# A change to a kernel

A Trainium2 kernel in raw Bass for eight cores. Each change is traced through the code before it is run; then its result is given, and at the end why.

## The inputs

From the reference program:

~~~python
D_MODEL = 1024
BATCH = 1
SEQ = 1024
DEPTH = 2
N_A_LAYERS = DEPTH // 2
N_B_LAYERS = DEPTH - N_A_LAYERS
PLE_DIM = 256
CONV_WIDTH = 31
CONV_EXPAND = 2
CONV_CH = CONV_EXPAND * D_MODEL
HEAD_DIM = 64
N_HEADS = D_MODEL // HEAD_DIM
ATTN_WIDTH = N_HEADS * HEAD_DIM
DILATION_GROUPS = ((128, 1), (512, 4), (2048, 16))
N_GROUPS = len(DILATION_GROUPS)
ROPE_THETA = 500000.0
ROPE_DIM = HEAD_DIM // 4
EPS = 1e-6
NEG_INF = -1e30
kernel_name = "yoco_conformer_dilated_hybrid"
_drawn_inputs = setup_inputs
def setup_inputs(seed: int = 0) -> dict:
    key = jax.random.key(seed)
    ks = jax.random.split(key, 20)
    f32 = jnp.float32
    def nrm(k, shape, fan_in):
        return jax.random.normal(k, shape, f32) * (fan_in ** -0.5)
    def gain(k, shape):
        return 1.0 + 0.02 * jax.random.normal(k, shape, f32)
    return {
        "x": jax.random.normal(ks[0], (BATCH, SEQ, D_MODEL), f32),
        "p": jax.random.normal(ks[1], (DEPTH, BATCH, SEQ, PLE_DIM), f32),
        "norm_g": gain(ks[2], (DEPTH, D_MODEL)),
        "w_in_a": nrm(ks[3], (N_A_LAYERS, D_MODEL, 3 * CONV_CH), D_MODEL),
        "conv_w": nrm(ks[4], (N_A_LAYERS, CONV_WIDTH, CONV_CH), CONV_WIDTH),
        "conv_b": 0.02 * jax.random.normal(ks[5], (N_A_LAYERS, CONV_CH), f32),
        "ln_g": gain(ks[6], (N_A_LAYERS, CONV_CH)),
        "ln_b": 0.02 * jax.random.normal(ks[7], (N_A_LAYERS, CONV_CH), f32),
        "w_out_a": nrm(ks[8], (N_A_LAYERS, CONV_CH, D_MODEL), CONV_CH),
        "kv_norm_g": gain(ks[9], (D_MODEL,)),
        "w_kv": nrm(ks[10], (D_MODEL, 2 * ATTN_WIDTH), D_MODEL),
        "k_norm_g": gain(ks[11], (HEAD_DIM,)),
        "w_in_b": nrm(ks[12], (N_B_LAYERS, D_MODEL, (N_GROUPS + 1) * ATTN_WIDTH), D_MODEL),
        "q_norm_g": gain(ks[13], (N_B_LAYERS, N_GROUPS, HEAD_DIM)),
        "w_out_b": nrm(ks[14], (N_B_LAYERS, ATTN_WIDTH, D_MODEL), ATTN_WIDTH),
        "ple_norm_g": gain(ks[15], (DEPTH, D_MODEL)),
        "w_ple_gate": nrm(ks[16], (DEPTH, D_MODEL, D_MODEL), D_MODEL),
        "w_ple_proj": nrm(ks[17], (DEPTH, PLE_DIM, D_MODEL), PLE_DIM),
    }
def setup_inputs(seed=0):
    import zlib
    import numpy as np
    out = dict(_drawn_inputs(seed))
    spreads = {}
    factors = {'norm_g': 6.3,
     'conv_b': 4.745,
     'ln_g': 8.0,
     'ln_b': 8.0,
     'kv_norm_g': 8.0,
     'k_norm_g': 8.0,
     'q_norm_g': 8.0,
     'ple_norm_g': 8.0}
    for name, (base, spread) in spreads.items():
        noise = np.random.default_rng([zlib.crc32(name.encode()), seed]).standard_normal(out[name].shape)
        drawn = base * np.exp(spread * noise) if base else spread * noise
        out[name] = __import__('jax').numpy.asarray(drawn.astype(out[name].dtype))
    for name, factor in factors.items():
        out[name] = (out[name] * factor).astype(out[name].dtype)
    return out
~~~

## The kernel

This version passes the check below. Parts that the changes do not touch are left out, as marked.

~~~python
from contextlib import ExitStack
import numpy as np
import concourse.bass as bass
from concourse import mybir
F32 = mybir.dt.float32
F32R = mybir.dt.float32r
BF16 = mybir.dt.bfloat16
ALU = mybir.AluOpType
ACT = mybir.ActivationFunctionType
AX = mybir.AxisListType
CORES = 8
P = 128
BANK = 512
D = 1024
S = 1024
CH = 2 * D
TAPS = 31
HEAD = 64
ROPE = HEAD // 4
PLE = 256
GROUPS = 3
# ... lines 22 to 31 left out
OWN = S // SPLIT
OTHER = NEAR // SPLIT
FAR = OWN - OTHER
NK = OWN + OTHER
# ... lines 36 to 41 left out
TOKENS = [(t, min(P, NK - t)) for t in range(0, NK, P)]
TILES = len(TOKENS)
# ... lines 44 to 67 left out
B_OUTA = 3 * CT
B_PROJ = B_OUTA + 2 * KT
B_GATE = B_PROJ + 2
B_V = B_GATE + KT
B_KQ = B_V + KT
# ... lines 73 to 79 left out
KQ = key_query_blocks()
AT_KQ = {b: B_KQ + n for n, b in enumerate(KQ)}
BLOCKS = B_KQ + len(KQ)
RAWS, PARTS = 3, 4
ACT_HI = list(range(3 * CT + 2 * LEAD)) + [AT_KQ[b] for b in KQ if b[0] == "q" or b[1] >= PARTS - 1]
POOL_HI = [n for n in range(BLOCKS) if n not in ACT_HI]
def with_key(n):
    before = KQ[n - PARTS - B_KQ] if n - PARTS >= B_KQ else ("k", 0)
    return before[1] if before[0] == "k" else before[2] + 3
HI_WITH_KEY = {m: [n for n in ACT_HI if B_KQ <= n <= AT_KQ["q", 1, 3] and with_key(n) == m] for m in range(PAIRS)}
# ... lines 90 to 105 left out
def build(nc, xT, xkT, p0T, p1T, vecs_in, w_in, w1_in, cs_in, qcs_in, qgain_in, ident_in, blk_in, mask_in, out):
    z_dram = nc.dram_tensor("z_dram", (CT * P, NK), F32, kind="Internal").ap()
    with ExitStack() as ctx:
        KB = 1024
        size = 207 * KB + 512
        ctx.enter_context(nc.sbuf_tensor("arena", [P, size], mybir.dt.uint8))
        base = nc.sbuf_base - size
        def at(name, shape, dt, off):
            n = int(np.prod(shape[1:])) * (2 if dt == BF16 else 4)
            assert off % 32 == 0 and off + n <= size, name
            return nc.alloc_sbuf_tensor_at(name, shape, dt, offset=base + off)
        ROW = NK * 4
        H_AT = 0
        U_AT = H_AT + KT * ROW
        Y_AT = U_AT + 64 * KB
        W_AT = Y_AT + CT * ROW
        T_AT = W_AT + (RAWS + 2 * PARTS) * 4 * KB
        H = at("H", [P, KT, NK], F32, H_AT)
        U = at("U", [P, 2 * KT, S], F32R, U_AT)
        UK = at("UK", [P, CT, NK], F32R, U_AT)
        Y = at("Y", [P, CT, NK], F32, Y_AT)
        YR = at("YR", [P, CT, NK], F32R, Y_AT)
# ... lines 128 to 132 left out
        def tail(name, shape, dt):
            off = cursor[0]
            n = int(np.prod(shape[1:])) * (2 if dt == BF16 else 4)
            cursor[0] = off + -(-n // 32) * 32
            return at(name, shape, dt, off)
# ... lines 138 to 145 left out
        r_at = cursor[0]
        R = tail("R", [P, NK], F32)
        SIG = tail("SIG", [P, S], F32)
        u1_at = cursor[0]
        TMP = tail("TMP", [P, NK], F32)
        glu_at = cursor[0]
        GLU = tail("GLU", [P, NK], F32)
        masks = tail("masks", [P, MASKS], BF16)
        cos = tail("cos", [P, NK], F32)
        sin = tail("sin", [P, NK], F32)
        qcs = tail("qcs", [P, 2 * ROPE], F32)
        qgain = tail("qgain", [P, GROUPS * P], F32)
        u1_lo_at = cursor[0]
        p0 = tail("p0", [P, PK, NK], F32)
        p1 = tail("p1", [P, PK, P], F32)
        r6 = tail("r6", [P, 3, 2 * GROUPS], F32)
        small = tail("small", [P, 16], F32)
        r_tok = tail("r_tok", [P, TILES], F32)
        linv = tail("linv", [P, 2], F32)
        hroot = tail("hroot", [P, 2], F32)
        u1 = at("u1", [P, KT, P], F32, u1_at)
        u1_lo = at("u1_lo", [P, KT, P], F32R, u1_lo_at)
        sg = at("sg", [P, 3, P], F32, u1_lo_at + KT * P * 4)
        assert KT * P <= 2 * NK and (KT + 3) * P <= PK * NK
# ... lines 170 to 173 left out
        assert (KT + 3) * S <= CT * NK
        glu = at("glu", [P, 2, SPLIT, PAD + OWN], F32, H_AT)
        prod = at("prod", [P, 2, NK], F32, H_AT + 2 * SPLIT * (PAD + OWN) * 4)
        part = at("part", [P, 2, NK], F32, H_AT + 2 * SPLIT * (PAD + OWN) * 4 + 2 * ROW)
        sum_sq = at("sum_sq", [P, NK], F32, H_AT + 2 * SPLIT * (PAD + OWN) * 4 + 4 * ROW)
        assert 2 * SPLIT * (PAD + OWN) * 4 + 5 * ROW <= KT * ROW
# ... lines 180 to 182 left out
        U_FREE = U_AT + CT * ROW
        p_hi = at("p_hi", [P, PK, NK], F32R, U_FREE)
        p_lo = at("p_lo", [P, PK, NK], F32R, U_FREE + PK * ROW)
        pp = at("pp", [P, KT, NK], F32, Y_AT)
        V_hi = at("V_hi", [P, KT, NK], F32R, Y_AT)
        V_lo = at("V_lo", [P, KT, NK], F32R, Y_AT + KT * ROW)
        gsq = at("gsq", [P, NK], F32, U_FREE)
        keys = at("keys", [P, PAIRS, NK], F32, U_AT)
        v_many = at("v_many", [P, TILES - 1, D], F32, U_FREE)
        v_last = at("v_last", [P, 1, D], F32, U_AT + KT * ROW)
        u1_hi = at("u1_hi", [P, KT, P], F32R, U_AT + KT * ROW + 4 * KB)
        K_AT = U_AT + KT * ROW + 8 * KB
        raw_g, k_square, r_k, shuf, turned_k = (
            at(n, [P, NK], F32, K_AT + j * ROW)
            for j, n in enumerate(("raw_g", "k_square", "r_k", "shuf", "turned_k")))
        assert K_AT + 5 * ROW <= U_FREE
# ... lines 199 to 207 stand in the diff
        prob = at("prob", [P, 2, MASKS], F32, off); off += 2 * MASKS * 4
        probT = at("probT", [P, 2, TILES * P], F32, off); off += 2 * TILES * P * 4
        qT = at("qT", [P, 2, GROUPS, P], F32, off); off += 2 * GROUPS * P * 4
        otok = at("otok", [P, 2, P], F32, off); off += 2 * P * 4
        oT = at("oT", [P, PAIRS, P], F32, off); off += PAIRS * P * 4
        assert off <= W_AT
        h2 = at("h2", [P, D], F32, H_AT)
        h2_square = at("h2_square", [P, D], F32, H_AT + 4 * KB)
        hT = at("hT", [P, KT, P], F32, H_AT + 8 * KB)
        gate1 = at("gate1", [P, D], F32, H_AT + 12 * KB)
        res = at("res", [P, D], F32, H_AT + 16 * KB)
        psum = ctx.enter_context(nc.psum_tensor("psum", [P, 8 * BANK], F32))
        def bank(b, n=1):
            return psum[:, b * BANK:(b + n) * BANK]
        def halves(ap):
            return ap.rearrange("p (h n) -> p h n", h=2)
        def wide(b):
            return bank(b, 2)[:, 0:NK]
        GB, GA, GZ = bank(0, 2), bank(2, 2), bank(4, 2)
        Z_BANKS = (4, 0)
        RAW_B, RAW_A = bank(4, 2), bank(6, 2)
        CONV = (psum[:, 6 * BANK:6 * BANK + OWN], psum[:, 7 * BANK:7 * BANK + OTHER])
        ACC = [0, 6, 4]
        STAT = wide(2)
        E2 = wide(6)
        K_ACC = [ACC[0]] + [ACC[1 + m % 2] for m in range(1, PAIRS)]
        V_BANKS = [ACC[j] + h for j in range(3) for h in range(2)]
        QP = (bank(0), bank(6))
        SC = (psum[:, BANK:BANK + NEAR], psum[:, 2 * BANK:2 * BANK + G1W], psum[:, 3 * BANK:3 * BANK + G2W])
# ... lines 237 to 242 stand in the diff
        GATE1 = (bank(3), bank(7))
        def sem(name):
            return ctx.enter_context(nc.semaphore(name))
        w_in_s = [sem(f"w_in{s}") for s in range(RAWS)]
        w1_in_s = [sem(f"w1_in{s}") for s in range(SLOTS1)]
        w_hi_pool, w_hi_act, w_split, gemm_done, w1_used = (
            sem(s) for s in ("w_hi_pool", "w_hi_act", "w_split", "gemm_done", "w1_used"))
        x_in = [sem(f"x_in{k}") for k in range(KT)]
        gain_in, vecs_s, misc_in, consts, zero_set = sem("gain_in"), sem("vecs_s"), sem("misc_in"), sem("consts"), sem("zero_set")
        x_sq, x_sum, x_stat = sem("x_sq"), sem("x_sum"), sem("x_stat")
        raw_hi, raw_lo, raw_used, raw_b, raw_a, frame_used = (
            sem(s) for s in ("raw_hi", "raw_lo", "raw_used", "raw_b", "raw_a", "frame_used"))
        n_log, n_root, n_tmp, n_hi, n_lo = (sem(s) for s in ("n_log", "n_root", "n_tmp", "n_hi", "n_lo"))
        sig_ready, glu_ready, glu_pad, conv_step, y_ready = (
            sem(s) for s in ("sig_ready", "glu_ready", "glu_pad", "conv_step", "y_ready"))
        z_ready, z_stored = sem("z_ready"), sem("z_stored")
        sums_zero, part_first, prod_ready, part_add, sq_ready, sum_add, sq_add = (
            sem(s) for s in ("sums_zero", "part_first", "prod_ready", "part_add", "sq_ready", "sum_add", "sq_add"))
        ln_stat, mean_copied, ln_step, ln_log, ln_root, x_back, rope_in = (
            sem(s) for s in ("ln_stat", "mean_copied", "ln_step", "ln_log", "ln_root", "x_back", "rope_in"))
        z_back = [sem("z_back0"), sem("z_back1")]
        y_cent, y_norm, y_silu, yz_ready, yz_hi, yz_lo = (
            sem(s) for s in ("y_cent", "y_norm", "y_silu", "yz_ready", "yz_hi", "yz_lo"))
        h_mix, h_sq, h_sum, h_stat = sem("h_mix"), sem("h_sq"), sem("h_sum"), sem("h_stat")
        p_high, p_low, proj_part, pp_ready = sem("p_high"), sem("p_low"), sem("proj_part"), sem("pp_ready")
        gate_sig, gate_mul, h_gate, g_sq, g_sum, g_stat = (
            sem(s) for s in ("gate_sig", "gate_mul", "h_gate", "g_sq", "g_sum", "g_stat"))
        v_high, v_low, eps_row_set, r_turned, r_copied, k_eps = (
            sem(s) for s in ("v_high", "v_low", "eps_row_set", "r_turned", "r_copied", "k_eps"))
        v_acc, v_ready, u1_ready, u1_high, u1_low = (
            sem(s) for s in ("v_acc", "v_ready", "u1_ready", "u1_high", "u1_low"))
        k_gain, k_sq, k_stat, k_log, k_root, k_step, k_ready = (
            sem(s) for s in ("k_gain", "k_sq", "k_stat", "k_log", "k_root", "k_step", "k_ready"))
# ... lines 276 to 283 stand in the diff
            sem(s) for s in ("pt_ready", "pt_copied", "o_ready", "o_tok", "ot_ready", "ot_copied"))
        h2_ready, h2_turned, hT_ready, h2_sq, h2_log, h2_root, g1_sig, g1_mul, res_ready, out_done = (
            sem(s) for s in ("h2_ready", "h2_turned", "hT_ready", "h2_sq", "h2_log", "h2_root",
                             "g1_sig", "g1_mul", "res_ready", "out_done"))
        MISC = 7 * 16
        sq_buf = (GLU, SIG[:, 0:NK])
        gsq_buf = (GLU, gsq)
        scratch = (TMP[:, :], SIG[:, 0:NK])
        mean = SIG[:, 0:NK]
        eps_row = SIG[:, 0:NK]
        gained = (raw_g, TMP)
        def vec(col):
            return vecs[:, col:col + 1]
        def tap(par, j):
            back = TAPS - 1 - j
            near, far = PAD - back // 2, PAD - (back + 1) // 2
# ... lines 300 to 303 left out
        def pieces(ap):
            return ap[:, 0:OWN], ap[:, OWN:NK]
        def v_tile(t):
            return v_many[:, t, :] if t < TILES - 1 else v_last[:, 0, :]
        LOWEST = [[small[:, 4 * b + g:4 * b + g + 1] for g in range(GROUPS)] for b in range(2)]
# ... lines 309 to 312 left out
        def _(sp):
            for n in range(BLOCKS):
# ... lines 315 to 327 left out
                if n == PARTS:
# ... lines 329 to 331 left out
                    sp.dma_start(qcs[:, :], qcs_in).then_inc(misc_in, 16)
                    sp.dma_start(qgain[:, :], qgain_in).then_inc(misc_in, 16)
                    sp.dma_start(p0[:, :, :], p0T).then_inc(misc_in, 16)
                    sp.dma_start(p1[:, :, :], p1T).then_inc(misc_in, 16)
            for n in range(len(ORDER1)):
# ... lines 337 to 339 left out
                elif n < SLOTS1:
                    sp.wait_ge(gemm_done, BLOCKS)
# ... lines 342 to 345 left out
        def _(pool):
# ... lines 347 to 349 left out
            def split(n):
                pool.wait_ge(w_in_s[n % RAWS], (n // RAWS + 1) * 16)
                if n >= PARTS:
                    pool.wait_ge(gemm_done, n - PARTS + 1)
                pool.tensor_tensor(zero[:, 1:2], zero[:, 0:1], zero[:, 0:1], ALU.add)
# ... lines 355 to 365 left out
            def add_products(c, lo, hi):
                for k in range(lo, hi):
# ... lines 368 to 373 left out
                    pool.tensor_tensor(part[:, c % 2, :], part[:, c % 2, :], prod[:, g % 2, :],
                                       ALU.add).then_inc(part_add, 1)
            def add_channel(c):
# ... lines 377 to 379 left out
                pool.tensor_tensor(sum_y[:, :], sum_y[:, :], Y[:, c, :], ALU.add).then_inc(sum_add, 1)
# ... lines 381 to 383 left out
                pool.tensor_tensor(sum_sq[:, :], sum_sq[:, :], R[:, :], ALU.add).then_inc(sq_add, 1)
# ... lines 385 to 416 left out
            for k in range(PK):
                low(B_OUTA + PARTS + k)
                pool.tensor_tensor(zero[:, 1:2], zero[:, 0:1], zero[:, 0:1], ALU.add)
# ... lines 420 to 431 left out
        def _(pe):
            U_hi, U_lo = U[:, 0:KT, :], U[:, KT:2 * KT, :]
            UK_hi, UK_lo = UK[:, 0:KT, :], UK[:, KT:2 * KT, :]
            def whole(ap):
                return [(ap[:, h * BANK:(h + 1) * BANK], h * BANK, BANK) for h in range(2)]
            def slots(ap):
                return [(ap[:, 0:OWN], 0, OWN), (ap[:, S - OTHER:S], OWN, OTHER)]
            def dense(ap):
                return [(ap[:, 0:OWN], 0, OWN), (ap[:, OWN:NK], OWN, OTHER)]
            def product(acc, n, wk, x_hi, x_lo, cut, start, stop):
                cols = slice(wk * P, wk * P + P)
                parts = ((W_hi, x_hi), (W_hi, x_lo), (W_lo, x_hi))
                for j, (w, x) in enumerate(parts):
                    for xs, to, n_cols in cut(x):
                        last = pe.matmul(acc[:, to:to + n_cols], w[:, n % PARTS, cols], xs,
                                         start=start and j == 0, stop=stop and j == 2)
                return last
            def gemm(n, acc, hi, lo, cut, start=True, stop=True, ready=None, shift=0, each=None):
                pe.wait_ge(w_split, n + 1)
                for k in range(KT):
                    if ready is not None:
                        pe.wait_ge(ready[0], ready[1] + k + 1)
                    last = product(acc, n, k, hi[:, k + shift, :], lo[:, k + shift, :], cut,
# ... lines 455 to 458 left out
            def add_stat(lhsT, squares, acc, start, stop, signal):
                n = squares.shape[-1]
                for lo, hi in ((0, BANK), (BANK, n)):
                    last = pe.matmul(acc[:, lo:hi], lhsT, squares[:, lo:hi], start=start, stop=stop,
# ... lines 463 to 470 left out
            for n, k in steps:
# ... lines 472 to 474 left out
                if k == KT - 1:
                    last.then_inc(gemm_done, 1)
# ... lines 477 to 481 left out
            for n, k in steps:
# ... lines 483 to 486 left out
                if k == KT - 1:
                    last.then_inc(gemm_done, 1)
            def z_gemm(n, acc):
                gemm(n, acc, U_hi, U_lo, slots, each=frame_used if n == Z_LAST[-1] else None).then_inc(gemm_done, 1)
            for c in range(1, CT):
                if c > 1:
                    pe.wait_ge(sig_ready, c)
                    gemm(AT0["b", c], GB, U_hi, U_lo, whole).then_inc(gemm_done, 1)
                    pe.wait_ge(glu_ready, c)
                    gemm(AT0["a", c], GA, U_hi, U_lo, whole).then_inc(gemm_done, 1)
# ... lines 497 to 511 left out
            for k in range(CT):
                pe.wait_ge(yz_lo, k + 1)
                for m in range(LEAD):
# ... lines 515 to 522 left out
                    if tile % KT == KT - 1:
                        last.then_inc(gemm_done, 1)
            for m in range(LEAD, KT):
                pe.wait_ge(h_mix, m - LEAD + 1)
                n, acc = B_OUTA + 2 * m, bank(ACC[m % 3], 2)
                gemm(n, acc, UK, YR, dense, stop=False).then_inc(gemm_done, 1)
                gemm(n + 1, acc, UK, YR, dense, start=False, shift=KT).then_inc(gemm_done, 1)
            pe.wait_ge(p_low, PK)
            for m in range(KT):
# ... lines 532 to 539 left out
                n, acc = B_PROJ + m // 4, bank(ACC[use % 3], 2)
                pe.wait_ge(w_split, n + 1)
                for k in range(PK):
                    last = product(acc, n, m % 4 * PK + k, p_hi[:, k, :], p_lo[:, k, :], dense, k == 0, k == PK - 1)
                last.then_inc(gemm_done if m % 4 == 3 else proj_part, 1)
            for m in range(KT):
# ... lines 546 to 550 left out
                gemm(B_GATE + m, bank(ACC[use % 3], 2), UK_hi, UK_lo, dense,
                     ready=(n_lo, KT) if m == 0 else None).then_inc(gemm_done, 1)
            for half in range(2):
                for kb in range(KT // 2):
                    n = B_V + half * (KT // 2) + kb
                    pe.wait_ge(w_split, n + 1)
                    for t, (t0, tn) in enumerate(TOKENS):
                        if kb == 0:
                            pe.wait_ge(*((v_ready, t + 1) if half else (gate_sig, KT - 2 + t // 2)))
                        for kk in range(2):
                            k = kb * 2 + kk
                            if half == 0 and t == 0:
                                pe.wait_ge(v_low, k + 1)
                            cols = slice(kk * BANK, (kk + 1) * BANK)
# ... lines 565 to 567 left out
                        if t == TILES - 1:
                            last.then_inc(gemm_done, 1)
                        elif kb == KT // 2 - 1:
                            last.then_inc(v_acc, 1)
                    if half == 0 and kb == 0:
                        pe.wait_ge(g_sum, KT)
                        add_stat(ones_d[:, :], R[:, :], STAT, True, True, g_stat)
                    if half == 0 and kb == KT // 2 - 2:
                        pe.wait_ge(n_root, 3)
                        pe.wait_ge(misc_in, MISC)
                        for t, (t0, tn) in enumerate(TOKENS):
                            last = pe.transpose(bank(2, 2)[0:tn, t * P:(t + 1) * P], R[:, t0:t0 + tn], ident[:, :])
                        last.then_inc(r_turned, 1)
            def key_stat(m):
                pe.wait_ge(k_eps, m + 1)
                if m:
                    pe.wait_ge(k_root, m)
                else:
# ... lines 586 to 591 stand in the diff
                    for kk in range(2):
                        k = j * 2 + kk
                        cols = slice(kk * BANK, (kk + 1) * BANK)
                        for i, (x, w) in enumerate(((u1_hi, W_hi), (u1_lo, W_hi), (u1_hi, W_lo))):
                            last = pe.matmul(QP[pair % 2], x[:, k, :], w[:, n % PARTS, cols],
                                             start=k == 0 and i == 0, stop=k == KT - 1 and i == 2)
                    last.then_inc(gemm_done, 1)
            for m in range(PAIRS):
                if m >= 3:
                    pe.wait_ge(k_sq, m - 1)
                else:
                    pe.wait_ge(v_ready, TILES + V_BANKS.index(K_ACC[m]) + 2)
                gemm(AT_KQ["k", m], bank(K_ACC[m], 2), V_hi, V_lo, dense).then_inc(gemm_done, 1)
                if m:
                    key_stat(m - 1)
                if ("q", 0, m - 2) in AT_KQ:
                    if m == 2:
                        pe.wait_ge(u1_low, 1)
                        pe.wait_ge(k_sq, 1)
                    project(0, m - 2, m - 1)
# ... lines 612 to 619 stand in the diff
            def scores(s):
                pair, hh = s // 2, s % 2
                rows = slice(hh * HEAD, (hh + 1) * HEAD)
                k_rows = keys[rows, pair, :]
                for g, ks in enumerate((k_rows[:, FAR:NK], k_rows[:, MID:OWN], k_rows[:, 0:OWN])):
                    if s:
                        pe.wait_ge(sc_masked, (s - 1) * GROUPS + g + 1)
                    pe.matmul(SC[g], qT[rows, pair % 2, g, :], ks, start=True, stop=True,
                              skip_group_check=True).then_inc(sc_ready, 1)
            def turn_probs(s):
                pe.wait_ge(p_sum, s + 1)
                if s:
                    pe.wait_ge(pt_copied, s)
                else:
                    pe.wait_ge(hq_ready, 1)
                for t, (t0, tn) in enumerate(TOKENS):
# ... lines 636 to 638 left out
            def weigh_values(s):
# ... lines 640 to 644 left out
                for t, (t0, tn) in enumerate(TOKENS):
                    last = pe.matmul(PVO[s % 2], probT[0:tn, s % 2, t * P:(t + 1) * P],
                                     v_tile(t)[0:tn, s * HEAD:(s + 1) * HEAD], start=t == 0, stop=t == TILES - 1,
# ... lines 648 to 654 left out
            def by_rows(x, n, accs, start, stop, parts=(0, 1)):
                loaded(n)
                for h in parts:
                    last = pe.matmul(accs[h], x, W1[:, n % SLOTS1, h * BANK:(h + 1) * BANK], start=start, stop=stop,
# ... lines 659 to 672 left out
            for s in range(HEADS):
# ... lines 674 to 692 left out
                for k, half in EARLY_OUT.get(s, ()):
                    project_out(k, (half,))
# ... lines 695 to 705 left out
            for k in range(PK):
                by_rows(p1[:, k, :], AT1["proj", k], (EMB[:, 0:BANK], EMB[:, BANK:2 * BANK]), k == 0, k == PK - 1)
# ... lines 708 to 715 left out
        def _(act):
            for k in range(0, KT, 2):
                act.dma_start(XF[:, k, :], xT[:, k, :]).then_inc(x_in[k], 16)
            def weights_hi(n):
                act.wait_ge(w_in_s[n % RAWS], (n // RAWS + 1) * 16)
                if n >= PARTS:
                    act.wait_ge(gemm_done, n - PARTS + 1)
                assert n in ACT_HI
                act.activation(W_hi[:, n % PARTS, :], W_raw[:, n % RAWS, :], ACT.Copy).then_inc(w_hi_act, 1)
            act.wait_ge(consts, 5)
            act.activation(warm[:, :], eps_d[:, 0:1], ACT.Copy)
            def raw_high(k):
                act.wait_ge(x_in[k], 16)
                act.activation(U[:, k, :], XF[:, k, :], ACT.Copy, scale=vec(V_NORM + k)).then_inc(raw_hi, 1)
# ... lines 730 to 757 left out
            def norm_hi(instance, k, dst, src):
                act.wait_ge(n_tmp, instance * KT + k + 1)
                act.activation(dst[:, k, :], src, ACT.Copy).then_inc(n_hi, 1)
            def frame_hi(k0, k1):
                for k in range(k0, k1):
                    if k < KT - 1:
                        act.wait_ge(raw_used, k + 1)
                    else:
                        act.wait_ge(gemm_done, 2)
# ... lines 767 to 774 left out
            def side_products(c, lo, hi):
                for k in range(lo, hi):
# ... lines 777 to 779 left out
                    for src, dst in zip(tap(c % 2, k), pieces(prod[:, g % 2, :])):
                        act.activation(dst, src, ACT.Copy, scale=vec(V_CW + c * TAPS + k)).then_inc(prod_ready, 1)
# ... lines 782 to 786 left out
            def z_out(n, acc):
                c = ORDER0[n][1]
                act.wait_ge(gemm_done, n + 1)
                if c:
                    act.wait_ge(z_stored, c * 16)
                act.activation(TMP[:, :], acc[:, 0:NK], ACT.Silu).then_inc(z_ready, 1)
# ... lines 793 to 812 left out
            for c in range(1, CT):
                n = AT0["b", c]
                act.wait_ge(gemm_done, n + 1)
# ... lines 816 to 845 left out
            act.activation(mean, STAT, ACT.Copy).then_inc(mean_copied, 1)
# ... lines 847 to 855 left out
            def ln_hi(c):
                act.wait_ge(yz_ready, c + 1)
                tiles = -(-(c + 1) * NK // S)
                if tiles < KT:
                    act.wait_ge(frame_used, tiles)
                else:
                    act.wait_ge(gemm_done, B_OUTA)
                act.activation(UK[:, c, :], Y[:, c, :], ACT.Copy).then_inc(yz_hi, 1)
# ... lines 864 to 886 left out
            def proj_copy(m):
                if m % 4 == 3:
                    act.wait_ge(gemm_done, B_PROJ + m // 4 + 1)
                else:
                    act.wait_ge(proj_part, m - m // 4 + 1)
                act.activation(pp[:, m, :], wide(ACC[(KT + m) % 3]), ACT.Copy).then_inc(pp_ready, 1)
# ... lines 893 to 901 left out
            def values_hi(m):
                act.activation(V_hi[:, m, :], H[:, m, :], ACT.Copy, scale=vec(V_KV + m)).then_inc(v_high, 1)
            for m in range(KT):
                act.wait_ge(gemm_done, B_GATE + m + 1)
                if m:
                    act.wait_ge(gate_mul, m)
                act.activation(SIG[:, 0:NK], wide(ACC[(2 * KT + m) % 3]), ACT.Sigmoid).then_inc(gate_sig, 1)
# ... lines 909 to 918 left out
            act.activation(r_tok[:, :], bank(2, 2)[:, 0:TILES * P:P], ACT.Copy).then_inc(r_copied, 1)
            act.wait_ge(r_copied, 1)
            for half in range(2):
                if half:
                    act.wait_ge(u1_ready, KT)
                    act.activation(u1_hi[:, :, :], u1[:, :, :], ACT.Copy).then_inc(u1_high, 1)
                for t, (t0, tn) in enumerate(TOKENS):
                    if t < TILES - 1:
                        act.wait_ge(v_acc, half * (TILES - 1) + t + 1)
                    else:
                        act.wait_ge(gemm_done, B_V + (half + 1) * (KT // 2))
                    act.activation(v_tile(t)[0:tn, half * BANK:(half + 1) * BANK], bank(V_BANKS[t])[0:tn, :],
                                   ACT.Copy, scale=r_tok[0:tn, t:t + 1]).then_inc(v_ready, 1)
            def query(pair):
                acc = QP[pair % 2]
                act.wait_ge(gemm_done, AT_KQ["q", pair, 3] + 1)
                if pair:
                    act.wait_ge(q_sum, pair)
                act.activation(qsq[:, :], acc[:, 0:GROUPS * P], ACT.Square).then_inc(q_sq, 1)
# ... lines 938 to 946 stand in the diff
                    if n in ACT_HI:
                        weights_hi(n)
            def query_log(pair):
                act.wait_ge(q_sum, pair + 1)
                r = r6[:, pair % 3, :]
                act.activation(r, r, ACT.Ln, bias=eps_d[:, 1:2]).then_inc(q_log, 1)
            def query_exp(pair):
                act.wait_ge(q_log, pair + 1)
                r = r6[:, pair % 3, :]
                act.activation(r, r, ACT.Exp, scale=-0.5).then_inc(q_root, 1)
            def query_copy(pair):
                act.wait_ge(qt_ready, pair + 1)
                act.activation(qT[:, pair % 2, :, :].rearrange("p g n -> p (g n)"), QP[pair % 2][:, 0:GROUPS * P],
                               ACT.Copy).then_inc(qt_copied, 1)
            def exps(s):
                act.wait_ge(sc_masked, GROUPS * (s + 1))
# ... lines 963 to 967 left out
            def copy_turned(s):
                act.wait_ge(pt_ready, s + 1)
                act.activation(probT[:, s % 2, :], PT, ACT.Copy).then_inc(pt_copied, 1)
            def output_copy(pair):
                act.wait_ge(ot_ready, pair + 1)
                act.activation(oT[:, pair, :], OT, ACT.Copy).then_inc(ot_copied, 1)
            for m in range(PAIRS):
                acc = wide(K_ACC[m])
                act.wait_ge(gemm_done, AT_KQ["k", m] + 1)
                if m >= 2:
                    act.wait_ge(k_step, 4 * (m - 2) + 1)
                act.activation(gained[m % 2][:, :], acc, ACT.Copy, scale=vec(V_KG)).then_inc(k_gain, 1)
                if m:
                    act.wait_ge(k_stat, m)
                act.activation(k_square[:, :], acc, ACT.Square).then_inc(k_sq, 1)
# ... lines 983 to 997 left out
            act.activation(hq[:, :], bank(4, 2), ACT.Copy).then_inc(hq_ready, 1)
# ... lines 999 to 1018 left out
            for k in range(KT):
                act.activation(hT[:, k, :], H2_T[:, k * P:(k + 1) * P], ACT.Copy,
# ... lines 1021 to 1026 left out
            for h in range(2):
                act.activation(gate1[:, h * BANK:(h + 1) * BANK], GATE1[h], ACT.Sigmoid,
                               scale=hroot[:, 1:2]).then_inc(g1_sig, 1)
            for h in range(2):
                act.wait_ge(res_ready, h + 1)
                act.dma_start(out[:, h * BANK:(h + 1) * BANK], res[:, h * BANK:(h + 1) * BANK]).then_inc(out_done, 16)
            act.wait_ge(out_done, 32)
        @block.vector
        def _(dve):
# ... lines 1036 to 1038 left out
            dve.memset(eps_d[:, 1:2], EPS * HEAD).then_inc(consts, 1)
            dve.memset(eps_d[:, 2:3], EPS * EPS).then_inc(consts, 1)
            def norm(instance, src, root, gain, buf, hi, lo, between={}):
                dve.wait_ge(n_root, instance + 1)
                done = instance * KT
                def scaled(k):
                    if k >= 2:
                        dve.wait_ge(n_lo, done + k - 1)
                    dve.scalar_tensor_tensor(out=buf[k % 2], in0=src[:, k, :], scalar=vec(gain + k), in1=root,
                                             op0=ALU.mult, op1=ALU.mult).then_inc(n_tmp, 1)
# ... lines 1049 to 1060 left out
            def raw_low(k):
                dve.wait_ge(raw_hi, k + 1)
                dve.scalar_tensor_tensor(out=U[:, KT + k, :], in0=XF[:, k, :], scalar=vec(V_NORM + k),
                                         in1=U[:, k, :].bitcast(F32), op0=ALU.mult, op1=ALU.subtract).then_inc(raw_lo, 1)
            def raw_add(k):
# ... lines 1066 to 1068 left out
                dve.tensor_tensor(R0[:, :], R0[:, :], XS[:, (k - 1) % 4, :], ALU.add).then_inc(x_sum, 1)
# ... lines 1070 to 1084 left out
            def root_b():
                dve.wait_ge(gemm_done, 1)
                dve.tensor_tensor(SIG[:, :], RAW_B, R0[:, :], ALU.mult).then_inc(raw_b, 1)
            def root_a():
                dve.wait_ge(gemm_done, 2)
                dve.tensor_tensor(filled(0), halves(RAW_A), halves(R0[:, :]), ALU.mult).then_inc(raw_a, 1)
            def gate_first():
                dve.wait_ge(raw_a, 1)
                dve.wait_ge(sig_ready, 1)
                dve.tensor_tensor(filled(0), filled(0), halves(SIG[:, :]), ALU.mult).then_inc(glu_ready, 1)
# ... lines 1095 to 1099 left out
            def gate_linear(c):
                dve.wait_ge(gemm_done, AT0["a", c] + 1)
# ... lines 1102 to 1105 left out
                dve.tensor_tensor(filled(c % 2), halves(GA), halves(SIG[:, :]), ALU.mult).then_inc(glu_ready, 1)
            def convolve(c):
# ... lines 1108 to 1112 left out
                for t in range(MAIN):
                    j = SIDE + t
                    for h, (src, acc, first, last) in enumerate(zip(
# ... lines 1116 to 1118 left out
                        step = dve.scalar_tensor_tensor(out=acc if t < MAIN - 1 else last, in0=src,
                                                        scalar=vec(V_CW + c * TAPS + j), in1=acc if t else first,
                                                        op0=ALU.mult, op1=ALU.add)
# ... lines 1122 to 1132 left out
            def ln_norm(c):
                dve.wait_ge(y_cent, c + 1)
                dve.tensor_tensor(Y[:, c, :], Y[:, c, :], STAT, ALU.mult).then_inc(y_norm, 1)
            def ln_gate(c):
                dve.wait_ge(y_silu, c + 1)
                dve.wait_ge(z_back[c % 2], (c // 2 + 1) * 16)
                dve.tensor_tensor(Y[:, c, :], Y[:, c, :], z_buf[c % 2][:, :], ALU.mult).then_inc(yz_ready, 1)
# ... lines 1140 to 1152 left out
            def add_square(m, buf, squared, signal):
                dve.wait_ge(squared, m + 1)
                if m:
                    dve.wait_ge(signal, m)
                    dve.tensor_tensor(R[:, :], R[:, :], buf[m % 2][:, :], ALU.add).then_inc(signal, 1)
# ... lines 1158 to 1160 left out
            for m in range(KT):
                dve.wait_ge(gemm_done, B_OUTA + max(2 * m + 2, 2 * LEAD))
                dve.tensor_tensor(H[:, m, :], H[:, m, :], wide(ACC[m % 3]), ALU.add).then_inc(h_mix, 1)
# ... lines 1164 to 1166 left out
            def values_low(m):
                dve.wait_ge(v_high, m + 1)
                dve.scalar_tensor_tensor(out=V_lo[:, m, :], in0=H[:, m, :], scalar=vec(V_KV + m),
                                         in1=V_hi[:, m, :].bitcast(F32), op0=ALU.mult, op1=ALU.subtract).then_inc(v_low, 1)
            norm(1, H, R[:, :], V_PLE, scratch, UK[:, 0:KT, :], UK[:, KT:2 * KT, :])
            for m in range(KT):
# ... lines 1173 to 1176 left out
                dve.tensor_tensor(TMP[:, :], SIG[:, 0:NK], pp[:, m, :], ALU.mult).then_inc(gate_mul, 1)
                dve.wait_ge(gate_mul, m + 1)
                dve.tensor_tensor(H[:, m, :], H[:, m, :], TMP[:, :], ALU.add).then_inc(h_gate, 1)
                if m:
                    add_square(m - 1, gsq_buf, g_sq, g_sum)
                    values_low(m - 1)
            add_square(KT - 1, gsq_buf, g_sq, g_sum)
            values_low(KT - 1)
            dve.wait_ge(n_root, 3)
            for k in range(KT):
                dve.scalar_tensor_tensor(out=u1[:, k, :], in0=queries(H[:, k, :]), scalar=vec(V_NORM + KT + k),
                                         in1=queries(R[:, :]), op0=ALU.mult, op1=ALU.mult).then_inc(u1_ready, 1)
            dve.wait_ge(u1_high, 1)
            dve.tensor_tensor(u1_lo[:, :, :], u1[:, :, :], u1_hi[:, :, :].bitcast(F32), ALU.subtract).then_inc(u1_low, 1)
            dve.wait_ge(misc_in, MISC)
            dve.tensor_scalar(qgain[:, :], qgain[:, :], -1.0, None, ALU.mult).then_inc(q_sign, 1)
            dve.wait_ge(rope_in, 32)
            turn = list(range(ROPE // 2, ROPE)) + list(range(ROPE // 2)) + list(range(ROPE, 32))
# ... lines 1195 to 1230 stand in the diff
                if s >= 2:
                    dve.wait_ge(p_exp, s - 1)
                    dve.wait_ge(pt_ready, s - 1)
                low = 3.0e38
                for g, (to, n, mask) in enumerate(((G2W, NEAR, 0), (G2W + NEAR, G1W, NEAR), (0, G2W, NEAR + G1W))):
                    dve.wait_ge(sc_ready, s * GROUPS + g + 1)
                    if g:
                        dve.wait_ge(sc_masked, s * GROUPS + g)
                    dve.tensor_tensor_reduce(prob[:, s % 2, to:to + n], SC[g], masks[:, mask:mask + n],
                                             r6[:, pair % 3, 2 * g + hh:2 * g + hh + 1], low, ALU.add, ALU.min,
                                             LOWEST[s % 2][g]).then_inc(sc_masked, 1)
                    low = LOWEST[s % 2][g]
            def add_groups(s):
                pr = prob[:, s % 2, :]
                dve.wait_ge(p_exp, s + 1)
                dve.tensor_tensor(pr[:, MID:G2W], pr[:, MID:G2W], pr[:, G2W + NEAR:MASKS], ALU.add).then_inc(p_step, 1)
                if s >= 2:
                    dve.wait_ge(o_tok, s - 1)
                dve.reciprocal(linv[:, s % 2:s % 2 + 1], small[:, 8 + s % 2:9 + s % 2]).then_inc(l_step, 1)
                dve.wait_ge(p_step, s + 1)
                dve.tensor_tensor(pr[:, FAR:OWN], pr[:, FAR:OWN], pr[:, OWN:OWN + OTHER], ALU.add).then_inc(p_sum, 1)
            def output(s):
                pair, hh = s // 2, s % 2
                cols = slice(hh * HEAD, (hh + 1) * HEAD)
                dve.wait_ge(o_ready, s + 1)
                dve.wait_ge(l_step, s + 1)
# ... lines 1257 to 1262 stand in the diff
                for step in steps:
                    if step == 0:
                        dve.wait_ge(k_gain, m + 1)
                        dve.wait_ge(k_root, m + 1)
                        if m:
                            dve.wait_ge(k_ready, m)
                        dve.tensor_tensor(turned_k[:, :], gained[m % 2][:, :], r_k[:, :], ALU.mult).then_inc(k_step, 1)
                    elif step == 1:
                        dve.wait_ge(k_step, 4 * m + 1)
                        dve.tensor_tensor(keys[:, m, :], turned_k[:, :], cos[:, :], ALU.mult).then_inc(k_step, 1)
                        if m + 1 < PAIRS:
                            key_eps(m + 1)
                    elif step == 2:
                        dve.wait_ge(k_step, 4 * m + 1)
                        dve.stream_shuffle(shuf[:, :], turned_k[:, :], turn).then_inc(k_step, 1)
                    elif step == 3:
                        dve.wait_ge(k_step, 4 * m + 3)
                        dve.tensor_tensor(shuf[:, :], shuf[:, :], sin[:, :], ALU.mult).then_inc(k_step, 1)
                    else:
                        dve.wait_ge(k_step, 4 * m + 4)
                        dve.tensor_tensor(keys[:, m, :], keys[:, m, :], shuf[:, :], ALU.add).then_inc(k_ready, 1)
# ... lines 1284 to 1300 left out
            for h in range(2):
                cols = slice(h * BANK, (h + 1) * BANK)
                dve.tensor_tensor(h2[:, cols], OUT[h], hq[:, cols], ALU.add).then_inc(h2_ready, 1)
            for h in range(2):
                cols = slice(h * BANK, (h + 1) * BANK)
                dve.wait_ge(g1_sig, h + 1)
                dve.tensor_tensor(gate1[:, cols], gate1[:, cols], EMB[:, cols], ALU.mult).then_inc(g1_mul, 1)
                dve.wait_ge(g1_mul, h + 1)
                dve.tensor_tensor(res[:, cols], h2[:, cols], gate1[:, cols], ALU.add).then_inc(res_ready, 1)
# ... lines 1310 to 1319 left out
def kernel(x, p, norm_g, w_in_a, conv_w, conv_b, ln_g, ln_b, w_out_a, kv_norm_g, w_kv, k_norm_g,
# ... lines 1321 to 1341 left out
    wv = w_kv[:, D:2 * D].reshape(KT // 2, 2, P, 2, BANK)
    blocks += [wv[kb, :, :, half].transpose(1, 0, 2).reshape(P, S) for half in range(2) for kb in range(KT // 2)]
    w_pairs = wb.reshape(KT // 2, 2, P, GROUPS + 1, PAIRS, P)
# ... lines 1345 to 1359 left out
    qgain = np.broadcast_to(np.tile(q_norm_g[0], (1, 2)).reshape(1, GROUPS * P), (P, GROUPS * P))
    half = ROPE // 2
    inv = f(500000.0) ** (-np.arange(half, dtype=f) * f(2.0 / ROPE))
    ident = np.eye(P, dtype=f)
    blk = np.kron(np.eye(2), np.ones((HEAD, HEAD))).astype(f) / f(HEAD)
    def features(rows):
        return rows.T.reshape(-1, P, rows.shape[0]).transpose(1, 0, 2)
    shared = {"in_vecs": vecs, "in_w": w_all, "in_w1": w1_all, "in_qgain": qgain, "in_ident": ident, "in_blk": blk}
    shared = {k: np.ascontiguousarray(v) for k, v in shared.items()}
    in_maps = []
    for core in range(CORES):
        positions, keys, queries = frame(core)
        ang = np.maximum(keys, 0).astype(f)[:, None] * inv[None, :]
        cs = np.zeros((2, P, NK), f)
        cs[0] = 1.0
        for head in range(2):
            for part in range(2):
                to = slice(head * HEAD + part * half, head * HEAD + (part + 1) * half)
                cs[0, to] = np.cos(ang).T
                cs[1, to] = (np.sin(ang) if part else -np.sin(ang)).T
        qa = ang[Q0:OWN]
        qcs = np.concatenate([np.cos(qa), np.cos(qa), -np.sin(qa), np.sin(qa)], axis=1)
# ... lines 1382 to 1386 left out
        arrays = {
            "in_xT": features(take(x[0], positions)), "in_xkT": features(take(x[0], keys)),
            "in_p0T": features(take(p[0, 0], keys)), "in_p1T": features(take(p[1, 0], queries)),
            "in_cs": cs, "in_qcs": qcs, "in_masks": np.concatenate(masks, axis=1).astype(ml_dtypes.bfloat16),
# ... lines 1391 to 1401 left out
    for core in range(CORES):
        result[0, frame(core)[2]] = r.results[core]["out_h"]
    return result
~~~

## The check

Each version is built for the chip and then run in the instruction-level simulator with its race detector on. The run must end, and the outputs must be finite and agree with the reference within bounds. A version can fail by a data race, a semaphore race, a deadlock, NaN or inf, wrong values, a read of memory that it has not written, or a refusal by the build. The simulator fills memory that was never written with NaN and refuses most reads of bytes that still belong to an earlier tile. The race detector takes semaphore waits and drains, with what follows from them, as order. Queue order serves between TensorE's matmuls and transposes, except in the row-tile case below; on another engine it does not order a compute instruction's write after an earlier compute instruction's read, whatever the distance. It also counts as data races, when nothing orders them, two engines on one PSUM bank and 32-partition quadrant, reads included; two matmuls from different row tiles of one tiling mode into one bank and quadrant; and two Pool instructions in which different Q7 cores both read or both write the same 16 partitions, the cores being counted from each operand's start partition. A wait on an engine's compute instruction covers its earlier compute instructions. Most reads of SBUF or PSUM bytes last written under another tensor's name are refused, padding included.

## Change 1, to the kernel above

~~~diff
--- before.py
+++ after.py
@@ -199,9 +199,9 @@
         qsq = at("qsq", [P, GROUPS * P], F32, glu_at)
         off = r_at
         qtok = at("qtok", [P, GROUPS * P], F32, off); off += GROUPS * P * 4
-        rope_a = at("rope_a", [P, 2 * GROUPS, ROPE], F32, off); off += 2 * GROUPS * ROPE * 4
         rope_b = at("rope_b", [P, 2 * GROUPS, ROPE], F32, off); off += 2 * GROUPS * ROPE * 4
-        graw = at("graw", [P, P], F32, off); off += P * 4
+        gcos = at("gcos", [P, 2 * GROUPS, ROPE], F32, off); off += 2 * GROUPS * ROPE * 4
+        gsin = at("gsin", [P, 2 * GROUPS, ROPE], F32, off); off += 2 * GROUPS * ROPE * 4
         assert off <= r_at + ROW
         off = Y_AT
         hq = at("hq", [P, D], F32, off); off += 4 * KB
@@ -237,6 +237,8 @@
         PT = psum[:, 4 * BANK:4 * BANK + TILES * P]
         PVO = [bank(7)[:, k * HEAD:(k + 1) * HEAD] for k in range(2)]
         OT = bank(7)[:, 2 * HEAD:2 * HEAD + P]
+        ROPE_A = psum[:, 4 * BANK + TILES * P:4 * BANK + TILES * P + 2 * GROUPS * ROPE].rearrange(
+            "p (h d) -> p h d", d=ROPE)
         OUT = (bank(6), bank(0))
         EMB = bank(1, 2)
         H2_T = bank(4, 2)
@@ -276,8 +278,8 @@
         hq_turned, hq_ready = sem("hq_turned"), sem("hq_ready")
         q_sq, q_sum, q_log, q_root, q_step, q_ready, qt_ready, qt_copied = (
             sem(s) for s in ("q_sq", "q_sum", "q_log", "q_root", "q_step", "q_ready", "qt_ready", "qt_copied"))
-        gate_exp, gate_raw, gate_step, gate_ready = (
-            sem(s) for s in ("gate_exp", "gate_raw", "gate_step", "gate_ready"))
+        gate_exp, gate_step, gate_ready, rope_set = (
+            sem(s) for s in ("gate_exp", "gate_step", "gate_ready", "rope_set"))
         sc_ready, sc_masked, p_exp, p_step, p_sum, l_step, q_sign = (
             sem(s) for s in ("sc_ready", "sc_masked", "p_exp", "p_step", "p_sum", "l_step", "q_sign"))
         pt_ready, pt_copied, o_ready, o_tok, ot_ready, ot_copied = (
@@ -586,6 +588,8 @@
                     pe.wait_ge(r_copied, 1)
                 add_stat(blk[:, :], k_square[:, :], STAT, True, True, k_stat)
             def project(pair, j0, j1):
+                if j0 == 0 and pair >= 2:
+                    pe.wait_ge(gate_ready, pair - 1)
                 for j in range(j0, j1):
                     n = AT_KQ["q", pair, j]
                     pe.wait_ge(w_split, n + 1)
@@ -612,8 +616,8 @@
             pe.wait_ge(k_sq, PAIRS - 1)
             project(1, 0, 3)
             def turn_queries(pair):
-                pe.wait_ge(gate_raw, pair + 1)
-                pe.wait_ge(q_ready, pair + 1)
+                pe.wait_ge(q_sq, pair + 1)
+                pe.wait_ge(q_ready, 2 * (pair + 1))
                 for g in range(GROUPS):
                     last = pe.transpose(QP[pair % 2][:, g * P:(g + 1) * P], qtok[:, g * P:(g + 1) * P], ident[:, :])
                 last.then_inc(qt_ready, 1)
@@ -938,9 +942,6 @@
                 if pair >= 3:
                     act.wait_ge(o_tok, 2 * (pair - 2))
                 act.activation(sg[:, pair % 3, :], acc[:, GROUPS * P:BANK], ACT.Exp, scale=-1.0).then_inc(gate_exp, 1)
-                if pair:
-                    act.wait_ge(gate_ready, pair)
-                act.activation(graw[:, :], acc[:, GROUPS * P:BANK], ACT.Copy).then_inc(gate_raw, 1)
             def query_weights_hi(s):
                 for j in range(2):
                     n = AT_KQ.get(("q", s // 2 + 2, s % 2 * 2 + j))
@@ -1195,36 +1196,36 @@
             def key_eps(m):
                 dve.wait_ge(k_sq, m + 1)
                 dve.tensor_tensor(k_square[:, :], k_square[:, :], eps_row, ALU.add).then_inc(k_eps, 1)
-            by_head = qtok[:, :].rearrange("p (h d) -> p h d", d=HEAD)
             half = ROPE // 2
+            def by_head(ap):
+                return ap[:, 0:GROUPS * P].rearrange("p (h d) -> p h d", d=HEAD)
+            def by_turn(ap):
+                return ap[:, :, 0:ROPE].rearrange("p h (t d) -> p h t d", t=2)
             def spread(ap, n):
                 return ap.unsqueeze(1).broadcast_to([P, 2 * GROUPS, n])
             def query(pair):
+                acc = QP[pair % 2]
                 dve.wait_ge(q_sq, pair + 1)
                 dve.tensor_reduce(r6[:, pair % 3, :], qsq[:, :].rearrange("p (h d) -> p h d", d=HEAD), AX.X,
                                   ALU.add).then_inc(q_sum, 1)
                 if pair:
                     dve.wait_ge(qt_ready, pair)
-                dve.wait_ge(gate_raw, pair + 1)
-                dve.wait_ge(q_sign, 1)
-                dve.tensor_tensor(qtok[:, :], QP[pair % 2][:, 0:GROUPS * P], qgain[:, :], ALU.mult).then_inc(q_step, 1)
-                dve.wait_ge(q_step, 4 * pair + 1)
-                dve.tensor_tensor(rope_a[:, :, :], by_head[:, :, 0:ROPE], spread(qcs[:, 0:ROPE], ROPE),
+                dve.wait_ge(gemm_done, AT_KQ["q", pair, 3] + 1)
+                dve.wait_ge(rope_set, 3)
+                dve.tensor_tensor(ROPE_A, by_head(acc)[:, :, 0:ROPE], gcos[:, :, :], ALU.mult).then_inc(q_step, 1)
+                dve.tensor_tensor(by_turn(rope_b), by_turn(by_head(acc)[:, :, 0:ROPE])[:, :, ::-1, :], by_turn(gsin),
                                   ALU.mult).then_inc(q_step, 1)
-                dve.tensor_tensor(rope_b[:, :, 0:half], by_head[:, :, half:ROPE],
-                                  spread(qcs[:, ROPE:ROPE + half], half), ALU.mult).then_inc(q_step, 1)
-                dve.tensor_tensor(rope_b[:, :, half:ROPE], by_head[:, :, 0:half],
-                                  spread(qcs[:, ROPE + half:2 * ROPE], half), ALU.mult).then_inc(q_step, 1)
-                dve.wait_ge(q_step, 4 * pair + 4)
-                dve.tensor_tensor(by_head[:, :, 0:ROPE], rope_a[:, :, :], rope_b[:, :, :], ALU.add).then_inc(q_ready, 1)
+                dve.tensor_tensor(by_head(qtok)[:, :, ROPE:HEAD], by_head(acc)[:, :, ROPE:HEAD],
+                                  by_head(qgain)[:, :, ROPE:HEAD], ALU.mult).then_inc(q_ready, 1)
+                dve.wait_ge(q_step, 2 * pair + 2)
+                dve.tensor_tensor(by_head(qtok)[:, :, 0:ROPE], ROPE_A, rope_b[:, :, :], ALU.add).then_inc(q_ready, 1)
                 g = sg[:, pair % 3, :]
                 dve.wait_ge(gate_exp, pair + 1)
                 dve.tensor_scalar(g, g, 1.0, None, ALU.add).then_inc(gate_step, 1)
                 dve.wait_ge(gate_step, 2 * pair + 1)
                 dve.reciprocal(g, g).then_inc(gate_step, 1)
                 dve.wait_ge(gate_step, 2 * pair + 2)
-                dve.wait_ge(gate_raw, pair + 1)
-                dve.tensor_tensor(g, g, graw[:, :], ALU.mult).then_inc(gate_ready, 1)
+                dve.tensor_tensor(g, g, acc[:, GROUPS * P:BANK], ALU.mult).then_inc(gate_ready, 1)
             def maxima(s):
                 pair, hh = s // 2, s % 2
                 dve.wait_ge(q_root, pair + 1)
@@ -1257,6 +1258,12 @@
                 dve.wait_ge(gate_ready, pair + 1)
                 dve.scalar_tensor_tensor(out=otok[:, pair % 2, cols], in0=PVO[s % 2], scalar=linv[:, s % 2:s % 2 + 1],
                                          in1=sg[:, pair % 3, cols], op0=ALU.mult, op1=ALU.mult).then_inc(o_tok, 1)
+            dve.wait_ge(q_sign, 1)
+            dve.tensor_tensor(gcos[:, :, :], by_head(qgain)[:, :, 0:ROPE], spread(qcs[:, 0:ROPE], ROPE),
+                              ALU.mult).then_inc(rope_set, 1)
+            for to, source, sine in ((0, half, ROPE), (half, 0, ROPE + half)):
+                dve.tensor_tensor(gsin[:, :, to:to + half], by_head(qgain)[:, :, source:source + half],
+                                  spread(qcs[:, sine:sine + half], half), ALU.mult).then_inc(rope_set, 1)
             dve.wait_ge(eps_row_set, 1)
             key_eps(0)
             def rotate(m, steps=range(5)):
~~~

### Trace

1. Hunks in order.
- Layout after `r_at`: `rope_a` and `graw` go; `gcos` and `gsin` come in after `rope_b`.
- New PSUM view `ROPE_A`, 96 columns just after `PT`, from column `4 * BANK + TILES * P`.
- Semaphores: `gate_raw` goes, `rope_set` comes.
- PE `project`: for `pair >= 2` and `j0 == 0` it waits `gate_ready >= pair - 1`.
- PE `turn_queries`: waits `q_sq >= pair + 1` and `q_ready >= 2 * (pair + 1)` in place of `gate_raw` and `q_ready >= pair + 1`.
- ACT `query`: the wait on `gate_ready` and the copy into `graw` are removed.
- DVE `query`: reads `acc` (the bank `QP[pair % 2]`) directly for rope, gain and gate; `q_step` rises 2 per pair, `q_ready` 2 per pair.
- DVE setup: three multiplies fill `gcos` and `gsin`, `rope_set` reaching 3.

2. Space. `qtok` is 384 * 4 = 1536 bytes. `rope_b`, `gcos` and `gsin` are 6 * 16 * 4 = 384 each, giving 1536 + 1152 = 2688. The old sum was 1536 + 384 + 384 + 512 = 2816, and it met the same assert against `ROW`. The new one is smaller and fits.

3. Do the early writes of `gcos` and `gsin` hit live bytes of `R`? Before them DVE has waited `u1_high >= 1`. ACT issues that instruction after its wait on `u1_ready >= KT` and after `r_copied`, which reads the result of the PE transposes of `R`. Both the DVE reads in `u1` and the PE transposes are therefore finished. Their inputs are ready too: `misc_in >= MISC` covers `qcs`, and `q_sign >= 1` covers the negated `qgain`. Three increments meet `rope_set >= 3`. Every byte of `gsin` is written: 0:8 from source 8:16 and 8:16 from source 0:8.

4. Is the arithmetic the same? Formerly rope_b[0:8] = q[8:16] * gain[8:16] * qcs[16:24]. Now `by_turn(...)[:, :, ::-1, :]` swaps the halves, so position 0:8 takes q[8:16] times `gsin[0:8]` = gain[8:16] * qcs[16:24]. The second half matches likewise. `ROPE_A` holds q * (gain * cos), and dims 16:64 get the plain gain. Values agree up to rounding.

5. Operand rules. Each new DVE instruction has one PSUM tensor input: `acc` with `gcos`, `acc` with `gsin`, `acc` with `qgain`, `ROPE_A` with `rope_b`, `g` with `acc`. The Trainium skill's PSUM page allows at most one, and wants 4-byte writes; `ROPE_A` is F32. The reversed axis is a middle free dim with a negative step, partition still dim 0. VectorE reads with a backward step are reported as measured on the SBUF page.

6. `ROPE_A` and `PT`. The left-out constants decide its bank. `V_BANKS` has six entries indexed by t, so `TILES` is at most 6. If it is 6, `PT` takes 768 columns, and `ROPE_A` starts at column 256 of bank 5, sharing that bank with `PT`. Its safety against `turn_probs` and `copy_turned` rests on the main loops, whose lines are left out; this stays open and is not counted.

7. Counts. For pair 0, DVE waits `q_step >= 2` after two increments; for pair 1, 4; for pair 7, 16. `q_ready` gives 2, 4, ..., 16, as `turn_queries` expects. The new `project` wait at pair 2 needs `gate_ready >= 1`, from `query(0)`; at pair 7 it needs 6, from `query(5)`. That orders the PE refill of a `QP` bank after the DVE gate read two pairs earlier. No cycle shows in these lines.

8. Now the removed `gate_raw`. In the old code ACT read the bank three times: Square, Exp, Copy. DVE waited for `gate_raw >= pair + 1` before touching it. Is there a substitute? Pair 0, ACT:
`act.activation(qsq[:, :], acc[:, 0:GROUPS * P], ACT.Square).then_inc(q_sq, 1)`, then
`act.activation(sg[...], acc[:, GROUPS * P:BANK], ACT.Exp, scale=-1.0).then_inc(gate_exp, 1)`.
DVE: `dve.wait_ge(q_sq, pair + 1)`, the reduce, `dve.wait_ge(gemm_done, AT_KQ["q", pair, 3] + 1)`, `dve.wait_ge(rope_set, 3)`, then the multiply reading `by_head(acc)`. `q_sq >= 1` covers the Square and earlier ACT work, but the Exp comes after it. `gemm_done` comes from PE and `rope_set` from DVE itself. `dve.wait_ge(gate_exp, pair + 1)` appears only after all four rope and gain instructions. In the other direction the Exp at pair 0 waits on no DVE signal after `q_sum`. So ACT Exp reads bank 0, columns 384:512, while DVE reads bank 0, columns 0:384, on the same partitions, with nothing between them. The PSUM page counts two readers on one bank and quadrant as a collision even at disjoint columns, and the check counts reads. The reduce in front probably separates them in time, yet it is no order with the Exp.

9. Does PE meet the same gap? `turn_queries(0)` waits `q_sq >= 1` and `q_ready >= 2`, then transposes into `QP[0][:, 0:384]`. After the second `q_ready` increment, DVE still has to do the add of 1.0, the reciprocal, and `dve.tensor_tensor(g, g, acc[:, GROUPS * P:BANK], ALU.mult)`, which reads bank 0. PE's wait does not cover it: `gate_ready` is waited for only in `project` and `output`. Thus a PE write and a DVE read of one bank are unordered, and here the two are likely to be close in time: three DVE operations remain, while PE is released at `q_ready`. The old code read `graw` in SBUF at this place.

10. The same PE write against the ACT Exp: `q_ready` comes from DVE before its `gate_exp` wait, and `q_sq` precedes Exp. That pair is unordered as well. `query_copy(0)` on ACT reads bank 0 after `qt_ready >= 1`, which again does not wait for `gate_ready`; a second ACT and DVE overlap on that bank is open.

11. Does another wait hide the pair-0 case? Between the listed DVE waits and the first multiply there is none, and `if pair: wait qt_ready` does not apply at 0. Inside `turn_queries` both waits are printed, directly before the transposes. Left-out loop lines could add an order only if the DVE queue or PE queue waited on something later than Exp or the gate multiply. The gate multiply sits in the same DVE function, after the increment that releases PE.

12. Weighing: layout, values, counts and operand rules hold. The unordered bank accesses of steps 8 and 9 arise at pair 0, and those of step 9 repeat for every pair, on every schedule as judged by semaphore order. The open `ROPE_A` question would give the same kind of fault. The forecast is a data race on a `QP` bank, first between the ACT Exp and the DVE rope multiply, or between PE's query transposes and the DVE gate multiply.

Verdict before the run: it fails with a data race (chance of passing: 4 in 100).

### Result

The version failed with a data race.

~~~text
PsumBankConflict: PSUM bank conflict (core 0): DVE READ(psum) and the earlier Activation READ(psum) both use PSUM bank 0, partitions 0-31, and nothing orders them: the earlier instruction is Activation instruction #571 and engine DVE is only synchronized with Activation instructions through #570.
Prior Instruction I-7758 : ACT Activation out=[dt.float32@sg_84_set:[[384, 128], [1, 128]]] in=[dt.float32@psum_set+384:[[4096, 128], [1, 128]], 0, -1, 0] func=ActivationFunctionType.Exp  update:S[gate_exp]++1
Current Instruction I-10079 : DVE TensorTensor wait:S[rope_set]>=3 out=[dt.float32@psum_set+2816:[[4096, 128], [1, 96]]] in=[dt.float32@psum_set:[[4096, 128], [64, 6], [1, 16]], dt.float32@gcos_111_set:[[96, 128], [1, 96]]] op=AluOpType.mult  update:S[q_step]++1
~~~

## Trying a fix

Step 8 found this fault: its gate Exp on ACT is #571, reading from psum+384, while the DVE multiply waiting on rope_set is covered only through #570, so bank 0 is shared unordered. Steps 9 and 10 name the sibling at turn_queries. Also, psum+2816 fixes step 6: 4 * 512 + 768, bank 5, beside PT.

~~~diff
--- before.py
+++ after.py
@@ -238,6 +238,4 @@
         PVO = [bank(7)[:, k * HEAD:(k + 1) * HEAD] for k in range(2)]
         OT = bank(7)[:, 2 * HEAD:2 * HEAD + P]
-        ROPE_A = psum[:, 4 * BANK + TILES * P:4 * BANK + TILES * P + 2 * GROUPS * ROPE].rearrange(
-            "p (h d) -> p h d", d=ROPE)
         OUT = (bank(6), bank(0))
         EMB = bank(1, 2)
@@ -619,4 +617,5 @@
                 pe.wait_ge(q_sq, pair + 1)
                 pe.wait_ge(q_ready, 2 * (pair + 1))
+                pe.wait_ge(gate_ready, pair + 1)
                 for g in range(GROUPS):
                     last = pe.transpose(QP[pair % 2][:, g * P:(g + 1) * P], qtok[:, g * P:(g + 1) * P], ident[:, :])
@@ -1212,14 +1211,16 @@
                     dve.wait_ge(qt_ready, pair)
                 dve.wait_ge(gemm_done, AT_KQ["q", pair, 3] + 1)
+                dve.wait_ge(gate_exp, pair + 1)
                 dve.wait_ge(rope_set, 3)
-                dve.tensor_tensor(ROPE_A, by_head(acc)[:, :, 0:ROPE], gcos[:, :, :], ALU.mult).then_inc(q_step, 1)
-                dve.tensor_tensor(by_turn(rope_b), by_turn(by_head(acc)[:, :, 0:ROPE])[:, :, ::-1, :], by_turn(gsin),
+                rope_a = by_head(acc)[:, :, 0:ROPE]
+                dve.tensor_tensor(by_turn(rope_b), by_turn(rope_a)[:, :, ::-1, :], by_turn(gsin),
                                   ALU.mult).then_inc(q_step, 1)
+                dve.wait_ge(q_step, 2 * pair + 1)
+                dve.tensor_tensor(rope_a, rope_a, gcos[:, :, :], ALU.mult).then_inc(q_step, 1)
                 dve.tensor_tensor(by_head(qtok)[:, :, ROPE:HEAD], by_head(acc)[:, :, ROPE:HEAD],
                                   by_head(qgain)[:, :, ROPE:HEAD], ALU.mult).then_inc(q_ready, 1)
                 dve.wait_ge(q_step, 2 * pair + 2)
-                dve.tensor_tensor(by_head(qtok)[:, :, 0:ROPE], ROPE_A, rope_b[:, :, :], ALU.add).then_inc(q_ready, 1)
+                dve.tensor_tensor(by_head(qtok)[:, :, 0:ROPE], rope_a, rope_b[:, :, :], ALU.add).then_inc(q_ready, 1)
                 g = sg[:, pair % 3, :]
-                dve.wait_ge(gate_exp, pair + 1)
                 dve.tensor_scalar(g, g, 1.0, None, ALU.add).then_inc(gate_step, 1)
                 dve.wait_ge(gate_step, 2 * pair + 1)
~~~

DVE now touches the QP bank only after the Exp, and PE transposes only after the gate multiply, which also orders query_copy. The cosine product stays in the QP bank, written in place once the swapped read is done, so bank 5 is untouched. The q_step totals stay 2 per pair. Both waits resemble the old gate_raw order, so a cycle is unlikely. The remaining risk is an order in the left-out loops that rested on gate_raw. Chance of passing: 85 in 100.

The patched version passed the check.

The run confirms that the patched version has no fault the check finds; it was not run on a chip. The `gate_exp` wait cures the reported race. The `gate_ready` wait closes the gap of step 9, which no run reported. Moving the cosine product out of bank 5 avoids a possible clash with `PT`, which depends on left-out loop lines; it was not tested alone. Given up are `ROPE_A`, and any overlap of the Exp with the rope reads or of the gate multiply with the transposes.

## Why change 1 failed

The deciding rule is the check's: two engines on one PSUM bank and quadrant need order, reads included, and disjoint columns do not help. The Trainium skill's PSUM page states the same collision for the chip.

Before the change, `dve.wait_ge(gate_raw, pair + 1)` protected these lines: the raw copy followed the Exp on ACT, so the wait covered both.

The chip outcome is unclear: by that page, accesses that overlap in time raise the error and mostly corrupt reads. The DVE reduce probably lets the short Exp finish first, but nothing guarantees it (not run).

The trace in hindsight. The forecast was right. Step 8 decided it and named the reported pair.

Step 5 is false in "Each new DVE instruction has one PSUM tensor input": the three multiplies that fill `gcos` and `gsin` have none. Its backward-step support is also stretched, since the page measured SBUF reads and `acc` is PSUM.

The result settles the count open in step 6: `TILES` is 6, and `ROPE_A` starts in bank 5 beside `PT`. Whether that clashes was not run.

Step 9's fault, PE transposes against the DVE gate read, was not reported. The patched version still reads the gate from the bank, but PE now waits for `gate_ready` before it transposes. Steps 6 and 11 rested on left-out loop lines, and so did step 12's claim that step 9's fault repeats for every pair; step 8's timing remark was a guess.

To carry over. When a copy out of a shared PSUM bank is removed together with its semaphore, list every earlier read on that engine which the wait also covered, and check that each consumer on another engine is still ordered after the last of them, by whatever wait, before it touches the same bank and quadrant, even only to read other columns.
